# A change to a kernel

A Trainium2 kernel in raw Bass for eight cores. Each change is traced through the code before it is run; then its result is given, and at the end why.

## The inputs

From the reference program:

~~~python
D_MODEL = 1024
BATCH = 32
SEQ = 256
DEPTH = 1
DEC_BATCH = 8
DEC_SEQ = 4096
PAST_LEN = 512
GRID_W = 64
D_RNN = 1024
RNN_HEADS = 16
RNN_HEAD_DIM = D_RNN // RNN_HEADS
CONV_W = 4
CONV_LEFT = 2
LRU_C = 8.0
D_GMLP = 1024
GMLP_GROUPS = 8
GMLP_GROUP_DIM = D_GMLP // GMLP_GROUPS
CHUNK = 128
D_FF = 2816
N_MOD = 9
EPS = 1e-6
IN_COLS = 2 * D_RNN + 2 * D_GMLP + 2 * D_MODEL
IN_SPLITS = (D_RNN, 2 * D_RNN, 2 * D_RNN + D_GMLP, 2 * D_RNN + 2 * D_GMLP,
             2 * D_RNN + 2 * D_GMLP + D_MODEL)
kernel_name = "hybrid_rglru_gmlp_diffusion_step"
def setup_inputs(seed: int = 0) -> dict:
    key = jax.random.key(seed)
    ks = jax.random.split(key, 40)
    nrm = lambda k, shape, s: jax.random.normal(k, shape, jnp.float32) * s
    gain = lambda k, shape: 1.0 + 0.02 * jax.random.normal(k, shape, jnp.float32)
    L = DEPTH
    a0 = jax.random.uniform(ks[18], (L, 2, D_RNN), jnp.float32, 0.9, 0.999)
    return {
        "x_prompt": nrm(ks[0], (BATCH, SEQ, D_MODEL), 1.0),
        "x_sample": nrm(ks[1], (DEC_BATCH, DEC_SEQ, D_MODEL), 1.0),
        "state_rnn_fwd": nrm(ks[2], (DEC_BATCH, DEPTH, D_RNN), 1.0),
        "state_rnn_bwd": nrm(ks[3], (DEC_BATCH, DEPTH, D_RNN), 1.0),
        "c": nrm(ks[4], (DEC_BATCH, D_MODEL), 1.0),
        "c_ctx": nrm(ks[5], (D_MODEL,), 1.0),
        "w_mod": nrm(ks[6], (L, D_MODEL, N_MOD * D_MODEL), D_MODEL ** -0.5),
        "b_mod": nrm(ks[7], (L, N_MOD * D_MODEL), 0.02),
        "norm1": gain(ks[8], (L, D_MODEL)),
        "norm2": gain(ks[9], (L, D_MODEL)),
        "norm3": gain(ks[10], (L, D_MODEL)),
        "ff1_gate": nrm(ks[11], (L, D_MODEL, D_FF), D_MODEL ** -0.5),
        "ff1_up": nrm(ks[12], (L, D_MODEL, D_FF), D_MODEL ** -0.5),
        "ff1_down": nrm(ks[13], (L, D_FF, D_MODEL), D_FF ** -0.5),
        "w_in": nrm(ks[14], (L, D_MODEL, IN_COLS), D_MODEL ** -0.5),
        "conv_w": nrm(ks[15], (L, CONV_W, D_RNN), CONV_W ** -0.5),
        "conv_b": nrm(ks[16], (L, D_RNN), 0.02),
        "w_r": nrm(ks[17], (L, 2, RNN_HEADS, RNN_HEAD_DIM, RNN_HEAD_DIM), RNN_HEAD_DIM ** -0.5),
        "b_r": nrm(ks[19], (L, 2, D_RNN), 0.02),
        "w_i": nrm(ks[20], (L, 2, RNN_HEADS, RNN_HEAD_DIM, RNN_HEAD_DIM), RNN_HEAD_DIM ** -0.5),
        "b_i": nrm(ks[21], (L, 2, D_RNN), 0.02),
        "lam": jnp.log(a0 / (1.0 - a0)),
        "gmlp_norm": gain(ks[22], (L, D_GMLP)),
        "w_s": nrm(ks[23], (L, GMLP_GROUPS, CHUNK, CHUNK), CHUNK ** -0.5),
        "b_s": gain(ks[24], (L, GMLP_GROUPS, CHUNK)),
        "w_br": nrm(ks[25], (L, D_RNN, D_MODEL), D_RNN ** -0.5),
        "w_bg": nrm(ks[26], (L, D_GMLP, D_MODEL), D_GMLP ** -0.5),
        "w_out": nrm(ks[27], (L, D_MODEL, D_MODEL), D_MODEL ** -0.5),
        "ff2_gate": nrm(ks[28], (L, D_MODEL, D_FF), D_MODEL ** -0.5),
        "ff2_up": nrm(ks[29], (L, D_MODEL, D_FF), D_MODEL ** -0.5),
        "ff2_down": nrm(ks[30], (L, D_FF, D_MODEL), D_FF ** -0.5),
        "norm_f": gain(ks[31], (D_MODEL,)),
    }
~~~

## The kernel

This version passes the check below. Parts that the changes do not touch are left out, as marked.

~~~python
import contextlib
import math
import numpy as np
import concourse.bass as bass
import concourse.mybir as mybir
from concourse.bass_utils import run_bass_kernel_spmd
F32 = mybir.dt.float32
BF16 = mybir.dt.bfloat16
I32 = mybir.dt.int32
AF = mybir.ActivationFunctionType
ALU = mybir.AluOpType
D = 1024
DFF = 2816
NJ = DFF // 128
NT = 10
EPS = 1e-6
# ... lines 17 to 22 stand in the diff
    def __init__(self, vb, f):
        self.vb = vb
        self.f = f
    def get(self):
        return self.f(self.vb.b)
class VB:
# ... lines 29 to 33 left out
def res(x):
    return x.get() if isinstance(x, Lazy) else x
class Prog:
    ENG = ("pe", "act", "dve", "pool", "sp")
    def __init__(self):
        self.ops = []
# ... lines 40 to 43 left out
        self.first = False
        self.groups = {}
    def add(self, eng, emit, reads=(), writes=(), dma=False, dur=0.1, tbl=None, cost=0.0, vbs=()):
        i = len(self.ops)
        deps = set()
        lw = self.last_w
        rd = self.readers
        for k in reads:
            j = lw.get(k)
            if j is not None:
                deps.add(j)
        for k in writes:
            j = lw.get(k)
            if j is not None:
                deps.add(j)
            r = rd.get(k)
            if r:
                deps.update(r)
        deps.discard(i)
        for k in reads:
            r = rd.get(k)
            if r is None:
                r = rd[k] = []
            r.append(i)
        for k in writes:
            lw[k] = i
            rd[k] = []
        for v in vbs:
            v.left += 1
        g = self.grp if eng == "act" and tbl is not None else None
        if g is not None:
            n = self.groups.setdefault(g, [0, 0])
            n[1] += 1
            if self.first:
# ... lines 78 to 84 stand in the diff
        left = [0] * n
        for i, op in enumerate(ops):
            left[i] = len(op["deps"])
            for d in op["deps"]:
                succ[d].append(i)
        ready = {e: [] for e in self.ENG}
        rt = [0.0] * n
# ... lines 92 to 103 left out
        def at(e, i):
# ... lines 105 to 122 left out
        while len(order) < n:
# ... lines 124 to 141 left out
            t0, e = best
# ... lines 143 to 161 left out
            dur = op["dur"]
# ... lines 163 to 171 left out
            for v in opens(op):
                banks.sort()
                _, v.b, prev = banks.pop(0)
                if prev is not None:
                    op["deps"].update(prev.users)
            end = t0 + dur
            free[e] = end
            if op["dma"]:
                st = max(end, dma_free)
                dma_free = st + op["cost"]
                end = dma_free + dma_lat
            for v in op["vbs"]:
                v.left -= 1
                v.users.append(i)
                if v.left == 0:
                    banks.append((end + lat, v.b, v))
            order.append(i)
# ... lines 189 to 196 stand in the diff
            newpos[i] = p
        out = []
        for i in order:
            op = ops[i]
            op["deps"] = {newpos[d] for d in op["deps"]}
            out.append(op)
        self.ops = out
        self.end = max(free.values())
    def build(self, nc, stack, dma_ring):
        ops = self.ops
        n_dma = {e: 0 for e in self.ENG}
        dma_ops = {e: [] for e in self.ENG}
        for i, op in enumerate(ops):
            if op["dma"]:
# ... lines 211 to 221 left out
        for i, op in enumerate(ops):
# ... lines 223 to 225 left out
            for d in sorted(op["deps"], reverse=True):
# ... lines 227 to 237 left out
                waits.append(d)
# ... lines 239 to 266 left out
        def run(engname, eng):
            for i, op in enumerate(ops):
                if op["eng"] != engname:
                    continue
                for d in op["waits"]:
                    sem, val, _ = ops[d]["sig"]
                    eng.wait_ge(sem, val)
# ... lines 274 to 277 left out
            if engname in dsem:
                n = n_dma[engname]
                K = dma_ring[engname]
                for j in range(min(n, K)):
                    last_n = ((n - 1 - j) // K) * K + j
                    eng.wait_ge(dsem[engname][j], 16 * (last_n // K + 1))
# ... lines 284 to 298 left out
def build_nc():
    nc = bass.Bass("TRN2", target_bir_lowering=False)
    P = Prog()
    def din(name, shape):
        return nc.dram_tensor(name, list(shape), F32, kind="ExternalInput").ap()
    def dout(name, shape):
        return nc.dram_tensor(name, list(shape), F32, kind="ExternalOutput").ap()
    def dscr(name, shape, dt):
        return nc.dram_tensor(name, list(shape), dt, kind="Internal").ap()
    xin = din("xin", [NT, 128, 4096])
    vecs = din("vecs", [128, 256])
    gvb_d = din("gvb", [128, D])
    bs_d = din("bs", [1, D])
# ... lines 312 to 316 left out
    PIECES = {"mod": (18, 4096), "gu1": (11, 4096), "wd1": (8, 2816), "wx": (2, 4096), "wg": (2, 4096),
              "wv": (2, 4096), "wu": (2, 4096), "f1": (4, 4096), "f2": (4, 4096), "wo": (2, 4096),
              "gu2": (11, 4096), "wd2": (8, 2816)}
    WSRC = {k: din("w_" + k, [n, 128, m]) for k, (n, m) in PIECES.items()}
    WSCR = {k: dscr("s_" + k, [n, 128, m], BF16) for k, (n, m) in PIECES.items() if k != "mod"}
# ... lines 322 to 328 left out
    with contextlib.ExitStack() as top:
        INFO = {}
        cur = [16640]
        def al(name, shape, dt, at=None):
            n = int(np.prod(shape[1:])) * (2 if dt == BF16 else 4)
            off = cur[0] if at is None else at
            if at is None:
                cur[0] += (n + GR - 1) // GR * GR
            h = nc.alloc_sbuf_tensor_at(name, list(shape), dt, offset=off)
            INFO[h[:].name] = (off, 2 if dt == BF16 else 4)
            return h
        PS = top.enter_context(nc.psum_tensor("PS", [128, 8, 512], F32))
        psname = PS[:].name
        def keys(ap):
            if isinstance(ap, Lazy):
                return [("vb", ap.vb.i)]
            st = ap.ap
            row = st[0][0]
            lo = hi = ap.offset % row
# ... lines 348 to 355 left out
        def ks(*aps):
            out = []
            for a in aps:
                if a is not None and not isinstance(a, (int, float)):
                    out.extend(keys(a))
            return out
        def vbs(*aps):
            return tuple({a.vb.i: a.vb for a in aps if isinstance(a, Lazy)}.values())
        def cols(ap):
            ap = ap.f(0) if isinstance(ap, Lazy) else ap
            n = 1
            for _, m in ap.ap[1:]:
                n *= m
            return n
# ... lines 370 to 373 left out
        def bank(v):
            return Lazy(v, lambda b: PS[:, b, :])
        def bankc(v, lo, hi):
            return Lazy(v, lambda b: PS[:, b, lo:hi])
        def mm(out, pairs, rd, start=True, stop=True, claim=(), before=None):
            def emit(e):
                n = len(pairs)
                ins = None
                o = res(out)
                for i, (l, rh) in enumerate(pairs):
                    ins = e.matmul(o, lhsT=l, rhs=rh, start=(start and i == 0), stop=(stop and i == n - 1))
                return ins
            P.add("pe", emit, ks(*rd) + ([("vo", before.i)] if before else []), ks(out, *claim) + [("vo", out.vb.i)], dur=len(pairs) * max(0.064, 0.000421 * cols(out)), vbs=vbs(out))
        TSET = {AF.Silu: 1, AF.Tanh: 3, AF.Gelu_apprx_tanh: 2, AF.Exp: 4, AF.Ln: 4, AF.Square: 7, AF.Copy: 7, AF.Identity: 7,
                AF.Sigmoid: 8, AF.Sin: 1}
        def act(out, in_, func, bias=None, scale=None, accum=None, claim=()):
            def emit(e):
                kw = {}
                if bias is not None:
                    kw["bias"] = bias
                if scale is not None:
                    kw["scale"] = scale
                if accum is not None:
                    kw["accum_out"] = accum
                return e.activation(out=out, in_=res(in_), func=func, **kw)
            P.add("act", emit, ks(in_, bias, scale), ks(out, accum, *claim), dur=0.17 + 0.00085 * cols(out) + (0.1 if bias is not None else 0.0),
                  tbl=TSET[func], vbs=vbs(in_))
        def tt(eng, out, in0, in1, op):
            P.add(eng, lambda e: e.tensor_tensor(out=out, in0=res(in0), in1=res(in1), op=op), ks(in0, in1), ks(out),
# ... lines 403 to 418 stand in the diff
        def dcost(ap, scale):
            sz = 2 if ap.dtype == BF16 else 4
            n = 1
            for _, m in ap.ap:
                n *= m
            return n * sz * scale / DMABW
        def ld(eng, out, in_, r=(), cast=False):
            P.add(eng, lambda e: e.dma_start(out=out, in_=in_), list(r), ks(out), dma=True, dur=ISSUE[eng],
                  cost=dcost(out, 2.6 if cast else 1.0))
        def st(eng, out, in_, w=()):
            P.add(eng, lambda e: e.dma_start(out=out, in_=in_), ks(in_), list(w), dma=True, dur=ISSUE[eng], cost=dcost(in_, 1.0))
        XG = [al("XG%d" % i, [128, 8, 512], F32) for i in range(2)]
        XM = al("XM", [128, 8, 512], BF16)
        HM = al("HM", [128, 8, 512], BF16)
        YG = al("YG", [128, 8, 512], BF16)
        ZB = al("ZB", [128, 8, 512], BF16)
        SQ = al("SQ", [128, 8, 512], BF16)
        NW = 4
        WR = [al("WR%d" % i, [128, 4096], BF16) for i in range(NW)]
        off = lambda t: INFO[t[:].name][0]
        hoff = [cur[0], cur[0] + NJ * 1024]
# ... lines 440 to 442 left out
        UT = [al("UT%d" % i, [128, 512], F32, at=hoff[0] + 8192 + 2048 * i) for i in range(4)]
        soff = cur[0]
        cur[0] = soff + 25344
        class Pool:
            def __init__(self, tag, spec):
                self.r = {}
                for nm, (n, cols, dt, at) in spec.items():
                    sz = cols * (2 if dt == BF16 else 4)
                    self.r[nm] = [al("%s%s%d" % (tag, nm, i), [128, cols], dt, at=at + sz * i) for i in range(n)]
                self.i = {nm: 0 for nm in spec}
            def get(self, nm):
                i = self.i[nm]
                self.i[nm] = i + 1
                return self.r[nm][i % len(self.r[nm])]
# ... lines 457 to 475 stand in the diff
        NTMP = 4
        TMP = [al("TMP%d" % i, [128, 512], F32) for i in range(NTMP)]
        BD = al("BD", [128, 2, 2, 8, 128], BF16)
        GVB = al("GVB", [128, D], F32)
        WST = al("WST", [128, 8, 128], BF16)
        BSH = al("BSH", [2, 8, 128], BF16)
# ... lines 482 to 499 left out
        XRC = al("XRC", [128, 8, 4], F32)
# ... lines 501 to 503 left out
        SB2 = al("SB2", [128, 8, 2], BF16)
        tcnt = [0]
        def temp():
            t = TMP[tcnt[0] % NTMP]
            tcnt[0] += 1
            return t
        def cond(t):
            return 0 if t < 8 else 1
        def sh_ap(c_, k, m):
            return MOD[:, c_, 3 * k * 8 + m:3 * k * 8 + m + 1]
# ... lines 514 to 536 stand in the diff
                        for kc in range(8):
                            ins = e.matmul(PS[:, b.b, (4 * h + m) * 2:(4 * h + m) * 2 + 2],
# ... lines 539 to 545 stand in the diff
                k = i // 3
                if i % 3 == 1:
                    stt(NS[:, c_, k, :], MOD[:, c_, 8 * i:8 * i + 8], 1.0, VT[:, R_N1 + 8 * k:R_N1 + 8 * k + 8], ALU.add, ALU.mult)
                elif i % 3 == 2:
                    ts("dve", GH[:, c_, k, :], MOD[:, c_, 8 * i:8 * i + 8], 0.5, None, ALU.mult)
        def norm_sq(xg, hh):
            act(SQ[:, 4 * hh:4 * hh + 4, :], xg[:, 4 * hh:4 * hh + 4, :], AF.Square)
        def norm_mm():
            b = nb()
            mm(bank(b), [(ONES[:], SQ[:, m, :]) for m in range(8)], [SQ[:], ONES[:]])
            return b
        def norm_rs(b, rs):
            act(rs[:], bank(b), AF.Ln, bias=EPSC[:, 0:1], scale=1.0 / D)
            act(rs[:], rs[:], AF.Exp, scale=-0.5)
# ... lines 560 to 573 left out
        def ff_gu(which, tiles, first):
            hold = {}
            def step(j):
# ... lines 577 to 580 left out
                for (xm, h) in tiles:
# ... lines 582 to 584 left out
                    sg = temp()
                    for (b, a) in ((bg, 0), (bu, 1)):
                        mm(bank(b), [(wv[:, a, kc, jj * 128:(jj + 1) * 128], xm[:, kc, :]) for kc in range(8)], [w[:], xm[:]],
                           claim=(sg[:],) if a == 0 else (), before=bg if a == 1 else None)
# ... lines 589 to 610 left out
        def wx_keys(i):
            return [("W", "wx", i, q) for q in range(4)]
        def wx_slice(pl, c, first):
            sl = pl.get("WX")
            i, q = c // 4, c % 4
            src = slice(q * 1024, (q + 1) * 1024)
            if first:
                ld("pool", sl[:], WSRC["wx"][i][:, src], cast=True)
                st("sp", WSCR["wx"][i][:, src], sl[:], [("W", "wx", i, q)])
            else:
                ld("sp", sl[:], WSCR["wx"][i][:, src], [("W", "wx", i, q)])
# ... lines 622 to 654 stand in the diff
            xc, xcb = xcv
            dc = 8 * d + c
            th = pl.get("TH")
            ti = pl.get("TI")
            spans = [(0, 512)] + ([(512, 513)] if W > 512 else [])
            for lo, hi in spans:
                for kind, dst, hb in ((0, th, HBR), (1, ti, HBI)):
                    b = nb()
                    mm(bankc(b, 0, hi - lo), [(BD[:, d, kind, c, :], xcb[:, s0 + lo:s0 + hi])],
                       [BD[:, d, kind, c, :], xcb[:, s0 + lo:s0 + hi]])
                    act(dst[:, lo:hi], bankc(b, 0, hi - lo), AF.Tanh, bias=hb[:, dc:dc + 1], scale=0.5)
            jobs[(p, c, d)] = dict(th=th, ti=ti, W=W, xc=xc[:, s0:s0 + W], dc=dc)
        def ix(j):
            W = j["W"]
            stt(j["ti"][:, 0:W], j["ti"][:, 0:W], 1.0, j["xc"], ALU.add, ALU.mult)
        def ex1(pl, j, g):
            W, dc = j["W"], j["dc"]
            A = j["th"][:, 0:W]
            j["bb"] = pl.get("BB")
            P.grp, P.first = g, True
            act(A, A, AF.Exp, bias=L4[:, dc:dc + 1], scale=L4[:, dc:dc + 1], claim=(j["bb"][:, 0:W],))
            P.grp, P.first = None, False
            j["g"] = g
            stt(j["bb"][:, 0:W], A, 0.99999994, A, ALU.min, ALU.mult)
        def ex2(j):
            B = j["bb"][:, 0:j["W"]]
# ... lines 681 to 683 left out
        def ex3(j):
            B = j["bb"][:, 0:j["W"]]
# ... lines 686 to 688 left out
        def bx(j):
            W = j["W"]
# ... lines 691 to 694 left out
        def scan_f(p, c, j):
            bb, A, W, h = j["bb"], j["th"], j["W"], j["ti"]
# ... lines 697 to 707 left out
        def scan_b(p, c, j):
            bb, A, h = j["bb"], j["th"], j["ti"]
# ... lines 710 to 719 left out
        def yr(c, jb, hf, g):
            bb = jb["ti"][:, 0:512]
            tt("dve", bb, bb, hf, ALU.add)
            tt("dve", g[:, c, :], g[:, c, :], bb, ALU.mult)
        clock = [0.0]
        def weave(main, sides):
# ... lines 726 to 728 left out
            t0 = clock[0]
# ... lines 730 to 743 left out
        tk8 = lambda t: t[:].rearrange("p a b -> p (a b)")
        def ld_x(t, xg):
            ld("sp", tk8(xg), xin[t])
# ... lines 747 to 773 left out
        def gr_steps(Ts, first):
            held = {}
            def step(T, c):
# ... lines 777 to 781 left out
                hm = T["hm"]
# ... lines 783 to 785 left out
        def v_steps(Ts, first):
            held = {}
            def step(T, n):
                if "w" not in held:
                    held["w"] = [piece("wv", 0, first), piece("wv", 1, first)]
                hm, vn = T["hm"], T["vn"]
# ... lines 792 to 808 left out
        def u_steps(Ts, first):
# ... lines 810 to 812 left out
            def um(T, g):
# ... lines 814 to 819 left out
                hm = T["hm"]
# ... lines 821 to 823 left out
            def mix(T, g):
                b = nb()
                vn = T["vn"]
                def emit(e):
# ... lines 828 to 844 left out
        def f_steps(loop, Ts, first):
            held = {}
            kind = "f1" if loop == 1 else "f2"
            def step(T, f):
# ... lines 849 to 851 left out
                hm, m2 = T["hm"], T["m2"]
# ... lines 853 to 858 left out
                src = T["yg"] if loop == 1 else T["gg"]
# ... lines 860 to 863 left out
                else:
                    m1 = temp()
                    stt(m1[:], ta[:], 1.0, bank(bo), ALU.add, ALU.mult)
                    tt("dve", T["yg"][:, f, :], m1[:], m2[:, f, :], ALU.add)
            return [(3.5, lambda T=T, f=f: step(T, f)) for f in range(8) for T in Ts]
        def out_steps(Ts, first):
            held = {}
            def step(T, m):
                if m % 4 == 0 and m not in held:
                    held[m] = held[m + 1] = held[m + 2] = held[m + 3] = piece("wo", m // 4, first)
                w = held[m]
                xg = T["xg"]
                o = (m % 4) * 1024
                b = nb()
                mg = T["yg"]
                mm(bank(b), [(w[:, o + kc * 128:o + (kc + 1) * 128], mg[:, kc, :]) for kc in range(8)], [w[:], mg[:]])
                stt(xg[:, m, :], bank(b), GH[:, cond(T["t"]), 1, m:m + 1], xg[:, m, :], ALU.mult, ALU.add)
# ... lines 881 to 887 stand in the diff
        memset("dve", LNH[:], math.log(0.5))
        memset("dve", EPSC[:], EPS)
        for c_ in range(2):
            act(SB2[:, :, c_], VT[:, 8 * c_:8 * c_ + 8], AF.Silu)
        sg_ = TMP[0][:, 0:16]
        act(sg_, VT[:, R_LAM:R_LAM + 16], AF.Sigmoid)
        act(LL[:], sg_, AF.Ln)
# ... lines 895 to 916 stand in the diff
        P.add("pool", lambda e: e.iota(RI[:], [[1, 64]], base=0, channel_multiplier=0), (), ks(RI[:]))
        cp("dve", QF, QI[:])
        cp("dve", RV, RI[:])
        act(FR, QF, AF.Exp, scale=-math.log(10000.0) / 256.0)
        for q2 in range(2):
            ts("dve", ANG[:, q2, :], RV, FR[:, q2:q2 + 1], None, ALU.mult)
        ts("dve", ANG[:, 2:4, :], ANG[:, 0:2, :], math.pi / 2, None, ALU.add)
        ts("dve", TQ, ANG, 1.0 / (2 * math.pi), 0.5, ALU.mult, ALU.add)
        cp("dve", KI[:], TQ)
        cp("dve", KF, KI[:])
        tt("dve", CM, KF, TQ, ALU.is_gt)
        tt("dve", KF, KF, CM, ALU.subtract)
        stt(ANG, KF, -2 * math.pi, ANG, ALU.mult, ALU.add)
        ts("dve", ANG, ANG, 3.14159, -3.14159, ALU.min, ALU.max)
        act(TAB[:], ANG, AF.Sin)
        for m in range(8):
            norm_apply(8, XG[0], 0, RS[0], XM, m)
# ... lines 934 to 939 stand in the diff
            lob = al("BSLO", [1, D], BF16, at=INFO[lo[:].name][0])
            tt("dve", lob[:], GVB[0:1, :], hi, ALU.subtract)
            st("sp", BSHS[0:1, :], hi, ["BSHS0"])
            st("sp", BSHS[1:2, :], lob[:], ["BSHS1"])
        def consts():
            ld("sp", BSH[:].rearrange("o g p -> o (g p)"), BSHS[:, :], ["BSHS0", "BSHS1"])
            ld("sp", GVB[:], gvb_d[:, :])
            ld("pool", WST[:].rearrange("p g q -> p (g q)"), wst_d[:, :])
            for d in range(2):
# ... lines 949 to 962 stand in the diff
            norm_apply(8, XG[0], 1, RS[0], HM, m)
        st_xa("sp", 8, XG[0])
# ... lines 965 to 1002 stand in the diff
            norm_rs(norm_mm(), RS[1])
# ... lines 1004 to 1018 stand in the diff
        ld_xa(8, XG[1])
        main = f_steps(2, Ts, True) + out_steps(Ts, True)
        sides = [(56.5, lambda: ld_xa(9, XG[0])), (56.6, lambda: ld("sp", tk8(XM), XM3[2], [("XM3", 2)]))]
        sides += [(72, lambda: st("pool", XB[0], tk8(XG[1]), [("XB", 0)]))]
        weave(main, sides)
        def n1_sides(t, xg, tl):
            r = [(tl, lambda: ld_x(t, xg))]
            for m in range(8):
                r.append((50 + 1.4 * m, lambda m=m: pos_add(t, xg, m)))
            r += norm_sides(t, 0, xg, RS[0], XM, 62, 66, 70, 77, 2.2)
            return r
        for A in range(8):
            xg = XG[A % 2]
            xo = XG[1 - A % 2]
            p = A - 1
            main = ff_gu(1, [(XM, H[0])], False) + ff_d(1, [(A, xg, H[0])], False)
# ... lines 1035 to 1041 stand in the diff
                sides = norm_sides(p, 1, xo, RS[1], HM, None, 0.1, 5, 6, 1.4)
                sides += [(0.2, lambda p=p, xo=xo: st_xa("pool", p, xo)), (18, lambda p=p: st_hm(p, HM))]
                held = {}
                def fconv(p, c, held):
                    if c % 4 == 0:
                        slot = held["w"] = WR[wcnt[0] % NW]
                        wcnt[0] += 1
                        ld("sp", slot[:], WSCR["wx"][c // 4], wx_keys(c // 4))
                    conv(PF, p, c, HM, held["w"], (c % 4) * 1024, J)
                    a, n, s0 = win(p)
                    st("pool", XCS[c][:, a:a + n], J[(p, c)][0][:, s0:s0 + n], [("XC", c, p)])
                def fscan(p, c):
                    j = J[(p, c, 0)]
# ... lines 1055 to 1057 left out
                    st("pool", HFS[c][:, a:a + n], j["ti"][:, s0:s0 + n], [("HF", c, p)])
                def fe1(p, c):
                    j = J[(p, c, 0)]
                    ex1(PF, j, (p, GF(p, c), 0 if (p, c, 1) not in J else 1))
                    ex2(j)
                    ex3(j)
                for c in range(8):
                    t0 = 19 + 5.6 * c
                    sides += [(t0, lambda p=p, c=c, held=held: fconv(p, c, held)),
# ... lines 1067 to 1072 stand in the diff
                sides += [(30, lambda: ld("sp", tk8(YG), XM3[1], [("XM3", 1)])), (60, lambda: ld("sp", tk8(XG[0]), XB[0], [("XB", 0)])),
                          (77, lambda: ld("sp", tk8(XM), XM3[0], [("XM3", 0)]))]
            sides.append((100, lambda xg=xg: norm_sq(xg, 0)))
            weave(main, sides)
        T7 = TC(7, 0, HM, YG, ZB, XG[0])
        T6 = TC(6, 0, HM, YG, ZB, XG[1])
        Ts = {t: TC(t, 0, HM, YG, ZB, XG[(7 - t) % 2]) for t in range(8)}
        T7, T6 = Ts[7], Ts[6]
        main = (ff_gu(2, [(XM, H[0]), (YG, H[1])], True) + ff_d(2, [(8, XG[0], H[0]), (9, XG[1], H[1])], True)
                + v_steps([T7], False) + u_steps([T7], False) + f_steps(1, [T7], False) + f_steps(2, [T7], False)
                + out_steps([T7], False) + v_steps([T6], False) + u_steps([T6], False) + gr_steps([T6], False))
        sides = norm_sides(7, 1, XG[1], RS[1], HM, None, 0.1, 7, 8, 1.4)
        sides += [(0.2, lambda: st_xa("sp", 7, XG[1])), (30, lambda: ld("sp", tk8(XG[1]), XB[1], [("XB", 1)]))]
# ... lines 1086 to 1110 left out
        for c in range(8):
            t0 = 36 + 22 * c
# ... lines 1113 to 1123 left out
        def b_ldxc(p, c):
            xc = PF.get("XC")
# ... lines 1126 to 1137 left out
        def b_gate(p, c):
            xc, xcb = J[(p, c)]
# ... lines 1140 to 1151 left out
        for A in range(7, -1, -1):
# ... lines 1153 to 1155 left out
            if A >= 1:
                B = A - 1
                T = Ts[B]
                main += f_steps(1, [T], False) + f_steps(2, [T], False) + out_steps([T], False)
                for c in range(8):
                    t0 = 6 + 8.3 * c
                    sides += [(t0 - 10, lambda B=B, c=c: b_ldxc(B, c)), (t0, lambda B=B, c=c: b_gate(B, c)),
                              (t0 + 7.5, lambda B=B, c=c: ix(J[(B, c, 1)])),
                              (74 + 4.5 * c, lambda B=B, c=c: b_ldhf(B, c)),
                              (77 + 4.5 * c, lambda B=B, c=c: b_e1(B, c)), (82.5 + 4.5 * c, lambda B=B, c=c: b_scan(B, c))]
                sides.append((40, lambda B=B, T=T: ld_xa(B, T["xg"])))
                sides += norm_sides(B, 2, T["xg"], RS[1], XM, 178, 186, 190, 193, 2.2)
                if A >= 2:
                    C = A - 2
# ... lines 1170 to 1176 stand in the diff
    f = lambda a: np.ascontiguousarray(np.asarray(a, dtype=np.float32))
    x_prompt, x_sample = f(inputs["x_prompt"]), f(inputs["x_sample"])
    c, c_ctx = f(inputs["c"]), f(inputs["c_ctx"])
    sf, sbw = f(inputs["state_rnn_fwd"]), f(inputs["state_rnn_bwd"])
    g = lambda n: f(inputs[n])[0]
    def kn(w):
# ... lines 1183 to 1218 left out
    for kind, nm in enumerate(("w_r", "w_i")):
# ... lines 1220 to 1250 left out
def kernel(**inputs):
    maps = make_in_maps(inputs)
    nc = build_nc()
    res = run_bass_kernel_spmd(nc, maps, core_ids=list(range(8)))
# ... lines 1255 to 1266 left out
~~~

## The check

Each version is built for the chip and then run in the instruction-level simulator with its race detector on. The run must end, and the outputs must be finite and agree with the reference within bounds. A version can fail by a data race, a semaphore race, a deadlock, NaN or inf, wrong values, a read of memory that it has not written, or a refusal by the build. The simulator fills memory that was never written with NaN and refuses most reads of bytes that still belong to an earlier tile.

## Change 1, to the kernel above

~~~diff
--- before.py
+++ after.py
@@ -17,6 +17,7 @@
 GR = 32
 DMABW = 270000.0
 SWITCH_BIAS = 6.0
+PE_LAT = 0.15
 R_C0, R_C1, R_BMOD, R_N1, R_N2, R_N3, R_NF = 0, 8, 16, 88, 96, 104, 112
 R_CW, R_CB, R_BR, R_BI, R_LAM, R_SF, R_SB = 128, 160, 168, 184, 200, 216, 224
 class Lazy:
@@ -78,7 +79,7 @@
                 n[0] += 1
         self.ops.append(dict(eng=eng, emit=emit, dma=dma, deps=deps, dur=dur, tbl=tbl, cost=cost, vbs=vbs, t=self.now, i=i,
                              grp=g, first=g is not None and self.first))
-    def schedule(self, nbanks, lat, dma_lat, switch, bias):
+    def schedule(self, nbanks, lat, pe_lat, dma_lat, switch, bias):
         ops = self.ops
         n = len(ops)
         succ = [[] for _ in range(n)]
@@ -189,8 +190,9 @@
             op["sim"] = (t0, end)
             for j in succ[i]:
                 left[j] -= 1
-                if rt[j] < end + lat:
-                    rt[j] = end + lat
+                w = end + (pe_lat if ops[j]["eng"] == "pe" and op["eng"] != "pe" else lat)
+                if rt[j] < w:
+                    rt[j] = w
                 if left[j] == 0:
                     unlock(j)
         for p, i in enumerate(order):
@@ -403,16 +405,16 @@
                   dur=0.15 + 0.00104 * cols(out), vbs=vbs(in0, in1))
         def ts(eng, out, in0, s1, s2, op0, op1=None):
             if op1 is None:
-                P.add(eng, lambda e: e.tensor_scalar(out=out, in0=in0, scalar1=s1, scalar2=None, op0=op0), ks(in0, s1), ks(out),
-                      dur=0.15 + 0.0008 * cols(out))
+                P.add(eng, lambda e: e.tensor_scalar(out=out, in0=res(in0), scalar1=s1, scalar2=None, op0=op0), ks(in0, s1), ks(out),
+                      dur=0.15 + 0.0008 * cols(out), vbs=vbs(in0))
             else:
-                P.add(eng, lambda e: e.tensor_scalar(out=out, in0=in0, scalar1=s1, scalar2=s2, op0=op0, op1=op1),
-                      ks(in0, s1, s2), ks(out), dur=0.15 + 0.0008 * cols(out))
+                P.add(eng, lambda e: e.tensor_scalar(out=out, in0=res(in0), scalar1=s1, scalar2=s2, op0=op0, op1=op1),
+                      ks(in0, s1, s2), ks(out), dur=0.15 + 0.0008 * cols(out), vbs=vbs(in0))
         def stt(out, in0, scalar, in1, op0, op1):
             P.add("dve", lambda e: e.scalar_tensor_tensor(out=out, in0=res(in0), scalar=scalar, in1=res(in1), op0=op0, op1=op1),
                   ks(in0, scalar, in1), ks(out), dur=0.18 + 0.0011 * cols(out), vbs=vbs(in0, in1))
         def cp(eng, out, in_):
-            P.add(eng, lambda e: e.tensor_copy(out=out, in_=in_), ks(in_), ks(out), dur=0.12 + 0.0005 * cols(out))
+            P.add(eng, lambda e: e.tensor_copy(out=out, in_=res(in_)), ks(in_), ks(out), dur=0.12 + 0.0005 * cols(out), vbs=vbs(in_))
         def memset(eng, ap, val):
             P.add(eng, lambda e: e.memset(ap, val), (), ks(ap), dur=0.1 + 0.0005 * cols(ap))
         ISSUE = {"sp": 0.08, "act": 0.08, "pool": 0.9}
@@ -457,19 +459,17 @@
         o = hoff[1]
         PF = Pool("F", {"TH": (8, 520, F32, o), "TI": (8, 520, F32, o + 16640), "BB": (3, 520, F32, o + 33280),
                         "XC": (3, 520, F32, o + 39520), "XCB": (2, 528, BF16, o + 45760), "HF": (3, 512, F32, o + 39520)})
-        PF.r["XR"] = PF.r["BB"]
-        PF.i["XR"] = 0
         assert o + 47872 <= cur[0]
         sq = off(SQ)
         PD = Pool("D", {"TH": (4, 520, F32, soff), "TI": (4, 520, F32, soff + 8320), "BB": (3, 520, F32, soff + 16640),
                         "XC": (2, 520, F32, sq), "XCB": (2, 528, BF16, sq + 4160), "WX": (1, 1024, BF16, soff + 22912)})
-        PD.r["XR"] = PD.r["BB"]
-        PD.i["XR"] = 0
         x0, x1 = off(XG[0]), off(XG[1])
         PC = Pool("C", {"TH": (4, 520, F32, soff), "TI": (4, 520, F32, soff + 8320), "BB": (4, 520, F32, soff + 16640),
-                        "XC": (4, 520, F32, x1), "XCB": (4, 528, BF16, x1 + 8320), "XR": (2, 520, F32, x0 + 8192),
-                        "WX": (1, 1024, BF16, x1 + 12544)})
-        PC.r["WX"].append(al("CWX1", [128, 1024], BF16, at=x0 + 12416))
+                        "XC": (3, 520, F32, x0 + 8192), "XCB": (1, 528, BF16, x0 + 14432), "WX": (3, 1024, BF16, hoff[1] + 16384)})
+        PC.r["XC"].append(al("CXC3", [128, 520], F32, at=hoff[0] + 16384))
+        PC.r["WX"].append(al("CWX3", [128, 1024], BF16, at=hoff[0] + 18464))
+        PC.r["XCB"].append(al("CXCB1", [128, 528], BF16, at=hoff[0] + 20512))
+        PC.r["XCB"] += [al("CXCB%d" % (2 + i), [128, 528], BF16, at=x1 + 1056 * i) for i in range(2)]
         G9 = al("G9", [128, 8, 512], BF16, at=x0)
         XGT = al("XGT", [128, 8, 512], F32, at=soff)
         RS = [al("RS%d" % i, [128, 512], F32) for i in range(2)]
@@ -514,23 +514,45 @@
         def vt(r):
             return VT[:, r:r + 1]
         wcnt = [0]
+        STQ = []
+        stc = [0]
         def piece(kind, idx, first=False):
             slot = WR[wcnt[0] % NW]
             wcnt[0] += 1
             n = PIECES[kind][1]
-            if first:
+            if first and STQ:
+                for q in range(2):
+                    z = slice(q * n // 2, (q + 1) * n // 2)
+                    sg = STQ[stc[0] % len(STQ)]
+                    stc[0] += 1
+                    ld("sp", sg[:, 0:n // 2], WSRC[kind][idx][:, z])
+                    cp("dve", slot[:, z], sg[:, 0:n // 2])
+                if kind != "mod":
+                    st("pool", WSCR[kind][idx], slot[:, 0:n], [("W", kind, idx)])
+            elif first:
                 ld("pool", slot[:, 0:n], WSRC[kind][idx], cast=True)
                 if kind != "mod":
                     st("sp", WSCR[kind][idx], slot[:, 0:n], [("W", kind, idx)])
             else:
                 ld("sp", slot[:, 0:n], WSCR[kind][idx], [("W", kind, idx)])
             return slot
-        def precast(kind, idx):
-            P.add("pool", lambda e: e.dma_start(out=WSCR[kind][idx], in_=WSRC[kind][idx]), [], [("W", kind, idx)], dma=True)
-        def mod_group(i):
+        def mod_group(i, slots=None, stage=None):
             b = nb()
             for h in range(2):
-                w = piece("mod", 2 * i + h, True)
+                if slots is None:
+                    w = piece("mod", 2 * i + h, True)
+                else:
+                    w = slots[h]
+                    if stage is None:
+                        ld("pool", w[:], WSRC["mod"][2 * i + h], cast=True)
+                    else:
+                        ld("sp", stage[h][:], WSRC["mod"][2 * i + h])
+                        for q in range(2):
+                            z = slice(2048 * q, 2048 * q + 2048)
+                            if q == 0:
+                                cp("dve", w[:, z], stage[h][:, z])
+                            else:
+                                act(w[:, z], stage[h][:, z], AF.Copy)
                 def emit(e, w=w, h=h):
                     ins = None
                     for m in range(4):
@@ -539,7 +561,7 @@
                                            lhsT=w[:, kc * 512 + m * 128:kc * 512 + (m + 1) * 128], rhs=SB2[:, kc, :],
                                            start=(kc == 0), stop=(kc == 7))
                     return ins
-                P.add("pe", emit, ks(w[:], SB2[:]), ks(bank(b)), dur=2.1, vbs=(b,))
+                P.add("pe", emit, ks(w[:], SB2[:]), ks(bank(b)), dur=1.1, vbs=(b,))
             for c_ in range(2):
                 pv = Lazy(b, lambda q, c_=c_: PS[:, q, 0:16].rearrange("p (r c) -> p r c", c=2)[:, :, c_])
                 tt("dve", MOD[:, c_, 8 * i:8 * i + 8], pv, VT[:, R_BMOD + 8 * i:R_BMOD + 8 * i + 8], ALU.add)
@@ -622,33 +644,31 @@
             return sl, 0
         def conv(pl, p, c, hm, w, o, jobs):
             b = nb()
-            mm(bank(b), [(w[:, o + kc * 128:o + (kc + 1) * 128], hm[:, kc, :]) for kc in range(8)], [w[:, o:o + 1024], hm[:]])
-            xr = pl.get("XR")
             xc = pl.get("XC")
             xcb = pl.get("XCB")
+            mm(bank(b), [(w[:, o + kc * 128:o + (kc + 1) * 128], hm[:, kc, :]) for kc in range(8)], [w[:, o:o + 1024], hm[:]],
+               claim=(xc[:, 0:512],))
             W = width(p)
+            tap = lambda k: vt(R_CW + 8 * k + c)
             if p < 8:
-                if p == 0:
-                    memset("dve", xr[:, 0:3], 0.0)
-                else:
-                    cp("dve", xr[:, 0:3], XRC[:, c, 0:3])
-                act(xr[:, 3:515], bank(b), AF.Copy)
+                act(xc[:, 0:512], bank(b), AF.Identity, bias=vt(R_CB + c), scale=tap(3))
+                if p == 7:
+                    ts("dve", xc[:, 512:513], bankc(b, 511, 512), tap(2), vt(R_CB + c), ALU.mult, ALU.add)
+                for k in (2, 1, 0):
+                    n0 = 3 - k
+                    stt(xc[:, n0:512], bankc(b, 0, 512 - n0), tap(k), xc[:, n0:512], ALU.mult, ALU.add)
+                    if p == 7 and k < 2:
+                        stt(xc[:, 512:513], bankc(b, 510 + k - 1, 510 + k), tap(k), xc[:, 512:513], ALU.mult, ALU.add)
+                    if p > 0:
+                        stt(xc[:, 0:n0], XRC[:, c, k:3], tap(k), xc[:, 0:n0], ALU.mult, ALU.add)
                 if p < 7:
-                    act(XRC[:, c, 0:3], bankc(b, 509, 512), AF.Copy)
-                else:
-                    memset("dve", xr[:, 515:516], 0.0)
-                src = [xr[:, k:k + W] for k in range(4)]
-                dst = xc[:, 0:W]
+                    cp("dve", XRC[:, c, 0:3], bankc(b, 509, 512))
             else:
-                x3 = xr[:, 0:518].rearrange("p (s l) -> p s l", l=259)
-                memset("dve", x3[:, :, 0:2], 0.0)
-                memset("dve", x3[:, :, 258:259], 0.0)
-                act(x3[:, :, 2:258], Lazy(b, lambda q: PS[:, q, :].rearrange("p (s l) -> p s l", l=256)), AF.Copy)
-                src = [x3[:, :, k:k + 256] for k in range(4)]
-                dst = xc[:, 0:512].rearrange("p (s l) -> p s l", l=256)
-            ts("dve", dst, src[0], vt(R_CW + c), vt(R_CB + c), ALU.mult, ALU.add)
-            for k in range(1, 4):
-                stt(dst, src[k], vt(R_CW + 8 * k + c), dst, ALU.mult, ALU.add)
+                act(xc[:, 0:512], bank(b), AF.Identity, bias=vt(R_CB + c), scale=tap(2))
+                x3 = xc[:, 0:512].rearrange("p (s l) -> p s l", l=256)
+                for k, lo, hi in ((1, 1, 256), (0, 2, 256), (3, 0, 255)):
+                    stt(x3[:, :, lo:hi], Lazy(b, lambda q, k=k, lo=lo, hi=hi: PS[:, q, :].rearrange("p (s l) -> p s l", l=256)[:, :, lo + k - 2:hi + k - 2]),
+                        tap(k), x3[:, :, lo:hi], ALU.mult, ALU.add)
             act(xcb[:, 0:W], xc[:, 0:W], AF.Copy)
             jobs[(p, c)] = (xc, xcb)
         def gate(pl, p, c, d, xcv, jobs, s0=0, W=512):
@@ -881,7 +901,6 @@
             return [(1.75, lambda T=T, m=m: step(T, m)) for T in Ts for m in range(8)]
         ld("sp", VT[:], vecs[:, :])
         ld_x(8, XG[0])
-        ld("sp", GVB[0:1, :], bs_d[:, :])
         memset("dve", ONES[:], 1.0)
         memset("dve", NEGH[:], -0.5)
         memset("dve", ONEC[:], 1.0)
@@ -895,22 +914,26 @@
         ts("dve", L4[:], LL[:], 4.0, None, ALU.mult)
         ts("dve", HBR[:], VT[:, R_BR:R_BR + 16], 0.5, None, ALU.mult)
         ts("dve", HBI[:], VT[:, R_BI:R_BI + 16], 0.5, None, ALU.mult)
-        mod_group(0)
-        mod_group(1)
-        ld("pool", tk8(XG[1]), xin[9])
+        STG = [al("STG%d" % i, [128, 4096], F32, at=hoff[0] + 16384 * i) for i in range(4)]
+        MS = [al("MS%d" % i, [128, 4096], BF16, at=off(t)) for i, t in enumerate((XM, YG, HM, ZB))]
+        mod_group(0, MS[0:2], STG[0:2])
+        mod_group(1, MS[2:4], STG[2:4])
+        for nm, at in (("0", off(BD)), ("1", off(GVB)), ("2", soff + 16384), ("3", off(HM))):
+            STQ.append(al("STQ" + nm, [128, 2048], F32, at=at))
+        ld_x(9, XG[1])
         for i in range(2):
             norm_sq(XG[i], 0)
             norm_sq(XG[i], 1)
             norm_rs(norm_mm(), RS[i])
-        QI = al("QI", [128, 2], I32, at=hoff[0])
-        SCR = al("SCR", [128, 2048], F32, at=hoff[0] + 4096)
+        QI = al("QI", [128, 2], I32, at=off(WST))
+        SCR = al("SCR", [128, 1280], F32, at=off(BD))
         QF = SCR[:, 0:2]
         FR = SCR[:, 32:34]
-        RI = al("RI", [128, 64], I32, at=hoff[0] + 128)
+        RI = al("RI", [128, 64], I32, at=off(WST) + 128)
         RV = SCR[:, 64:128]
         ANG = SCR[:, 256:512].rearrange("p (a b) -> p a b", b=64)
         TQ = SCR[:, 512:768].rearrange("p (a b) -> p a b", b=64)
-        KI = al("KI", [128, 4, 64], I32, at=hoff[0] + 1024)
+        KI = al("KI", [128, 4, 64], I32, at=off(WST) + 512)
         KF = SCR[:, 768:1024].rearrange("p (a b) -> p a b", b=64)
         CM = SCR[:, 1024:1280].rearrange("p (a b) -> p a b", b=64)
         P.add("pool", lambda e: e.iota(QI[:], [[128, 2]], base=0, channel_multiplier=1), (), ks(QI[:]))
@@ -934,6 +957,7 @@
         for m in range(8):
             norm_apply(9, XG[1], 0, RS[1], YG, m)
         def bsh():
+            ld("sp", GVB[0:1, :], bs_d[:, :])
             hi = BSH[0:1, :, :].rearrange("o g p -> o (g p)")
             cp("dve", hi, GVB[0:1, :])
             lo = TMP[0]
@@ -949,14 +973,17 @@
                 ld("pool", BD[:, d].rearrange("p a c n -> p (a c n)"), bd_d[d])
         T8 = TC(8, 0, HM, YG, ZB, XG[1])
         T9 = TC(9, 1, XM, SQ, G9, XG[0])
-        sides = [(20, bsh), (60, lambda: ld_x(0, XGT)), (150, consts),
-                 (62, lambda: mod_group(2)), (120, lambda: mod_group(3)), (165, lambda: mod_group(4))]
+        sides = [(60, lambda: ld_x(0, XGT)),
+                 (45, lambda: mod_group(2)), (100, lambda: mod_group(3)), (140, lambda: mod_group(4))]
         for m in range(8):
             sides.append((90 + 2 * m, lambda m=m: pos_add(0, XGT, m)))
         sides += norm_sides(0, 0, XGT, RS[0], ZB, 108, 112, 118, 122, 3)
         sides.append((150, lambda: st("sp", XM3[2], tk8(ZB), [("XM3", 2)])))
-        sides.append((205, lambda: norm_sq(XG[0], 0)))
+        sides += [(205, lambda: norm_sq(XG[0], 0))]
         weave(ff_gu(1, [(XM, H[0]), (YG, H[1])], True) + ff_d(1, [(8, XG[0], H[0]), (9, XG[1], H[1])], True), sides)
+        STQ.clear()
+        bsh()
+        consts()
         norm_sq(XG[0], 1)
         norm_rs(norm_mm(), RS[0])
         for m in range(8):
@@ -965,38 +992,47 @@
         J = {}
         def GF(p, c):
             return c // 2
-        def c_front(c):
-            w, o = wx_slice(PC, c, True)
-            for T in (T8, T9):
+        WXH = {}
+        def c_front(k):
+            T = (T8, T9)[k % 2]
+            for c in (2 * (k // 2), 2 * (k // 2) + 1):
+                if k % 2 == 0:
+                    WXH[c] = wx_slice(PC, c, True)
+                w, o = WXH[c]
                 conv(PC, T["t"], c, T["hm"], w, o, J)
-        def c_gates(c):
+        def kk(k):
+            return 8 + k % 2, (2 * (k // 2), 2 * (k // 2) + 1)
+        def c_gates(k):
+            t, cs = kk(k)
             for d in range(2):
-                for T in (T8, T9):
-                    gate(PC, T["t"], c, d, J[(T["t"], c)], J)
-        def jobs(c):
-            return [J[(t, c, d)] for d in range(2) for t in (8, 9)]
-        def c_ix(c):
-            for j in jobs(c):
+                for c in cs:
+                    gate(PC, t, c, d, J[(t, c)], J)
+        def jobs(k):
+            t, cs = kk(k)
+            return [J[(t, c, d)] for d in range(2) for c in cs]
+        def c_ix(k):
+            for j in jobs(k):
                 ix(j)
-        def c_e1(c):
-            for j in jobs(c):
-                ex1(PC, j, ("C", c))
-        def c_e2(c):
-            for j in jobs(c):
+        def c_e1(k):
+            for j in jobs(k):
+                ex1(PC, j, ("C", k))
+        def c_e2(k):
+            for j in jobs(k):
                 ex2(j)
-            for j in jobs(c):
+            for j in jobs(k):
                 ex3(j)
-        def c_scan(c):
-            for j in jobs(c):
+        def c_scan(k):
+            t, cs = kk(k)
+            for j in jobs(k):
                 bx(j)
-            for t in (8, 9):
+            for c in cs:
                 scan_f(t, c, J[(t, c, 0)])
-            for t in (8, 9):
+            for c in cs:
                 scan_b(t, c, J[(t, c, 1)])
-        def c_yr(c):
-            for T in (T8, T9):
-                t = T["t"]
-                yr(c, J[(t, c, 1)], J[(t, c, 0)]["ti"][:, 0:512], T["gg"])
+        def c_yr(k):
+            t, cs = kk(k)
+            for c in cs:
+                yr(c, J[(t, c, 1)], J[(t, c, 0)]["ti"][:, 0:512], (T8, T9)[k % 2]["gg"])
         def n9():
             norm_sq(XG[1], 0)
             norm_sq(XG[1], 1)
@@ -1004,15 +1040,15 @@
             for m in range(8):
                 norm_apply(9, XG[1], 1, RS[1], XM, m)
             st_xa("sp", 9, XG[1])
-        sides = [(0, n9), (15, lambda: c_front(0)), (26, lambda: c_gates(0)), (30, lambda: c_ix(0))]
+        sides = [(2, n9), (1, lambda: c_front(0)), (9, lambda: c_gates(0)), (13, lambda: c_ix(0))]
         for c in range(8):
-            t0 = 34 + 22 * c
+            t0 = 17 + 22 * c
             sides += [(t0, lambda c=c: c_e1(c)), (t0 + 3.5, lambda c=c: c_e2(c)), (t0 + 9, lambda c=c: c_scan(c)),
                       (t0 + 12, lambda c=c: c_yr(c))]
             if c < 7:
                 sides += [(t0 + 3, lambda c=c: c_front(c + 1)), (t0 + 13, lambda c=c: c_gates(c + 1)),
                           (t0 + 18, lambda c=c: c_ix(c + 1))]
-        sides += [(100, lambda: mod_group(5)), (165, lambda: mod_group(6)), (215, lambda: mod_group(7))]
+        sides += [(100, lambda: mod_group(5)), (150, lambda: mod_group(6)), (180, lambda: mod_group(7))]
         Ts = [T8, T9]
         main = gr_steps(Ts, True) + v_steps(Ts, True) + u_steps(Ts, True) + f_steps(1, Ts, True)
         weave(main, sides)
@@ -1035,7 +1071,7 @@
             if A == 0:
                 sides = norm_sides(8, 2, XG[1], RS[0], HM, 0.1, 0.2, 4, 6, 1.2) + norm_sides(9, 2, XG[0], RS[1], ZB, 4.1, 4.2, 8, 16, 1.2)
                 sides += [(17, lambda: st("pool", XM3[0], tk8(HM), [("XM3", 0)])), (26, lambda: st("pool", XM3[1], tk8(ZB), [("XM3", 1)])), (0.1, lambda: st("pool", XB[1], tk8(XG[0]), [("XB", 1)])),
-                          (28, lambda: ld_x(0, XG[0])), (30, lambda: mod_group(8))]
+                          (28, lambda: ld_x(0, XG[0]))]
                 for m in range(8):
                     sides.append((40 + 1.2 * m, lambda m=m: pos_add(0, XG[0], m)))
             else:
@@ -1067,6 +1103,8 @@
                               (t0 + 7.9, lambda p=p, c=c: gate(PF, p, c, 0, J[(p, c)], J)),
                               (t0 + 12.9, lambda p=p, c=c: ix(J[(p, c, 0)])),
                               (77 + 4.5 * c, lambda p=p, c=c: fe1(p, c)), (82.5 + 4.5 * c, lambda p=p, c=c: fscan(p, c))]
+            if A == 3:
+                sides.append((40, lambda: mod_group(8)))
             if A < 7:
                 sides += n1_sides(A + 1, xo, 30)
             else:
@@ -1170,7 +1208,7 @@
                     sides.append((170.5, lambda C=C: ld_hm(C)))
                     main += v_steps([Ts[C]], False) + u_steps([Ts[C]], False) + gr_steps([Ts[C]], False)
             weave(main, sides)
-        P.schedule(8, 0.1, 2.0, 1.3, SWITCH_BIAS)
+        P.schedule(8, 0.1, PE_LAT, 2.0, 1.3, SWITCH_BIAS)
         P.build(nc, top, {"sp": 16, "act": 4, "pool": 16, "pe": 1, "dve": 1})
     return nc
 def make_in_maps(inputs):
~~~

### Trace

1. The diff, hunk by hunk.
- `PE_LAT`, `schedule`: a different latency estimate for PE successors.
- `ts`, `cp`: accept Lazy PSUM operands, register `vbs`.
- Pools: `XR` removed; PC's XC, XCB, WX move to x0, x1, hoff[0], hoff[1].
- `piece`: staged fp32 load into `STQ`, DVE cast into `WR`; `precast` removed.
- `mod_group`: optional `slots`, `stage`; groups 0, 1 use `STG`, `MS`.
- `conv`: taps read the PSUM bank directly; ACT writes xc, DVE accumulates; XRC written by DVE.
- GVB row load moves into `bsh`; QI, RI, KI move to WST, SCR to BD.
- `bsh`, `consts` after the first weave; `STQ.clear()`.
- C phase: job k covers tile 8+k%2 and channels 2(k//2), +1; new times.
- `mod_group(8)` moves to A == 3.

2. Dependencies come from `keys`, which appears to use the `INFO` offset with granule `GR = 32`; its body is left out. Aliased SBUF tensors therefore are taken to share byte keys. A PSUM access has key `("vb", i)`: `mm` writes it, `act`, `ts`, `stt`, `cp` read it. In `add`, a read depends only on `lw.get(k)`; two readers get no edge from the vb key.

3. Is there a PSUM read-read overlap of ACT and DVE in `conv`? The Trainium skill, PSUM — Partial Sum Buffer, says any two engines on one bank and quadrant collide, ScalarE read against VectorE read included. Readers of bank b, case p < 8:
- ACT: `act(xc[:, 0:512], bank(b), AF.Identity, ...)`, writes xc bytes 0..2047.
- `stt(xc[:, n0:512], bankc(...), tap(k), xc[:, n0:512])` reads xc written by ACT: RAW edge, ordered after ACT.
- `cp("dve", XRC[:, c, 0:3], bankc(b, 509, 512))` for p < 7: for p > 0 it writes XRC, read by `stt(xc[:, 0:n0], XRC...)`, which reads xc after ACT; WAR chain orders it after ACT.
- p == 0: no stt reads XRC. The cp reads vb (edge to mm only) and writes XRC[:, c]. Its first writer is this cp; nothing ties it to ACT.

4. Follow p == 0, c = 0, in A = 1. After mm, ACT's `act` and DVE's `cp` both become ready. The stts wait on ACT. The scheduler reorders (`self.ops = out`), picking from `ready` lists, so the cp, ready at mm end, can be placed ahead of the three stts, which are ready only after ACT's 0.17+0.435+0.1 = 0.7 us plus latency. If DVE is free then, the cp is issued with a wait on PE alone, and reads columns 509..511 of bank b while ACT reads 0..511, all 128 partitions. If the cp lands behind a stt, the DVE queue (strict FIFO, per the same PSUM page) and the stt's wait on ACT separate them. The pick rule is left out; eight channels give eight chances.

5. Case p == 7: `ts("dve", xc[:, 512:513], bankc(b, 511, 512), tap(2), ...)`. It writes bytes 2048..2051 of xc. XC slots are 520×4 = 2080 = 65×32 bytes, PD's from `sq = off(SQ)`, a multiple of 32, so byte 2048 starts a new granule; ACT's keys end at 2047. No edge between this ts and ACT: reads are vb, VT; write is a granule ACT does not touch. It is added directly after the act and is the first DVE op of the conv in program order, so any order that keeps trace order or readiness puts it before the stts. It waits on mm and on old users of that granule. ACT waits on mm. Both read bank b unordered: a read-read bank conflict between two engines. In the passing code both PSUM readers in `conv` were `act`, one engine. Whether the p == 7 conv uses this function is in left-out lines 1086 to 1123, but `if p == 7` branches exist only for it, and the old code had the same case.

6. Does the checker count a read-read pair? The check names a PSUM bank conflict among data races; the skill makes reads against reads an error. Elsewhere in printed passing code: `ff_gu` uses separate banks bg, bu; `mod_group` reads by DVE only; `norm_rs` by ACT only. The `claim` on mm ties only the xc[0:512] slot to PE. Nothing printed closes steps 4 and 5.

7. Values in `conv`. Old p < 8: xr[3+i] = ps[i], out[i] = Σ tap k · ps[i+k−3]. New: tap 3 with ps[i]; k with n0 = 3−k: xc[n0+j] += tap k · ps[j], matching; xc[0:n0] uses XRC[k:3], old xr[i+k], matching. Column 512: tap 2·ps[511], tap 1·ps[510] (`510+1-1`), tap 0·ps[509], tap 3·0. Correct. p ≥ 8: old out[i] = Σ tap k · ps[i+k−2]; new k=1 lo 1 reads 0..254; k=0 reads 0..253; k=3 reads 1..255. Correct. Each stt has at most one PSUM input, which is legal.

8. Staging. STG: 4×16384 = 65536 bytes from hoff[0]; H takes 2×22528 = 45056, then soff holds 25344, total 70400. Fits. MS[0] = XM, MS[1] = YG, MS[2] = HM, MS[3] = ZB, each 8192 bytes; overwritten later under byte keys. STQ tiles are 8192 bytes: STQ0 is BD (8192); STQ1 covers GVB 4096, WST 2048, BSH 2048 = 8192; STQ2 at soff+16384 ends at 24576 < 25344 and lies past XGT (16384); STQ3 is HM. n//2 is 2048 or 1408. SCR (5120 in BD) and QI, RI, KI (to WST+1536) are all traced before the first weave's pieces. HM is rewritten after the weave; BD, GVB, WST, BSH are loaded by `bsh`, `consts` after `STQ.clear()`. Each is written before read.

9. PC layout. XC at x0+8192..14432, XCB0 to 15488 < 16384; G9 uses x0..8192. CXC3 hoff[0]+16384..18464, CWX3 to 20512, CXCB1 to 21568 ≤ 22528. WX at hoff[1]+16384..22528. The vn and m2 placements are left out. CXCB2, 3 overlay XG[1] columns 0..527. XCB order: front(0) at time 1 takes slots 0, 1; n9 at time 2 reads XG[1] and stores it; front(1) at 20 takes slots 2, 3, after n9 in trace. Closed by those times. front(0) uses HM, written before the weave; front(1) uses XM from n9.

10. Rotation. XC 4 slots, 2 per front: front(k+2) at t0+25 reuses slots read by ix(k) long before. WX 4 slots, 2 per even k, reused at k+4. TH, TI 4 per gates: gates(k+1) at t0+13 follows yr(k) at t0+12. Fine.

11. `mod_group(8)` fills GH[:, :, 2], used by ff2 after the A loop; A == 3 precedes it. Group 2 at 45 precedes ff_d; groups 3, 4 precede the mod-1 norm; group 5 precedes `out_steps`; 6, 7 precede A == 0. `WR` rotation with shifted mod times depends on `weave` and step holds, partly left out; group 8 at time 40 takes two of four slots while fconv holds one from time 19 through 41.4: fconv's slot s, mod two, ff_gu pieces about every 7 us: more than three allocations pass between 19 and 35.8, c = 3; at 41.4 a new slot is taken for c = 4, so the first hold ends at 35.8. The second hold starts after the mod pair. Closed.

12. Weighing. Values, layout and order of constants hold. The faults found are unordered ACT and DVE reads of one PSUM bank: possible at p == 0 (the XRC cp), near certain at p == 7 (the ts on column 512). The forecast is a data race reported as a PSUM bank conflict; a pass needs the detector to ignore read-read pairs.

Verdict before the run: it fails with a data race (chance of passing: 35 in 100).

### Result

The version failed with a data race.

~~~text
PsumBankConflict: PSUM bank conflict (core 0): DVE READ(PS) and the earlier Activation READ(PS) both use PSUM bank 3, partitions 0-31, and nothing orders them: the earlier instruction is Activation instruction #479 and engine DVE is only synchronized with Activation instructions through #478.
Prior Instruction I-21205 : ACT Activation out=[dt.float32@FXC0_83_set:[[520, 128], [1, 512]]] in=[dt.float32@PS_set+1536:[[4096, 128], [1, 512]], dt.float32@VT_143_set+160:[[256, 128], [1, 1]], dt.float32@VT_143_set+152:[[256, 128], [1, 1]], 0] func=ActivationFunctionType.Identity  update:S[s_act]++1
Current Instruction I-26271 : DVE TensorCopy out=[dt.float32@XRC_161_set:[[32, 128], [1, 3]]] in=[dt.float32@PS_set+2045:[[4096, 128], [1, 3]]] 
~~~

## Trying a fix

Step 4 found this. `XRC` at offset 0 is c = 0, and VT offsets 160 and 152 are its bias and tap 3. The DVE TensorCopy at PS+2045 reads columns 509 to 511 of bank 3, unordered with Activation #479, which reads PS+1536. Step 5's p == 7 `ts` has the same gap.

~~~diff
--- before.py
+++ after.py
@@ -404,16 +404,16 @@
             P.add(eng, lambda e: e.tensor_tensor(out=out, in0=res(in0), in1=res(in1), op=op), ks(in0, in1), ks(out),
                   dur=0.15 + 0.00104 * cols(out), vbs=vbs(in0, in1))
-        def ts(eng, out, in0, s1, s2, op0, op1=None):
+        def ts(eng, out, in0, s1, s2, op0, op1=None, after=()):
             if op1 is None:
-                P.add(eng, lambda e: e.tensor_scalar(out=out, in0=res(in0), scalar1=s1, scalar2=None, op0=op0), ks(in0, s1), ks(out),
+                P.add(eng, lambda e: e.tensor_scalar(out=out, in0=res(in0), scalar1=s1, scalar2=None, op0=op0), ks(in0, s1, *after), ks(out),
                       dur=0.15 + 0.0008 * cols(out), vbs=vbs(in0))
             else:
                 P.add(eng, lambda e: e.tensor_scalar(out=out, in0=res(in0), scalar1=s1, scalar2=s2, op0=op0, op1=op1),
-                      ks(in0, s1, s2), ks(out), dur=0.15 + 0.0008 * cols(out), vbs=vbs(in0))
+                      ks(in0, s1, s2, *after), ks(out), dur=0.15 + 0.0008 * cols(out), vbs=vbs(in0))
         def stt(out, in0, scalar, in1, op0, op1):
             P.add("dve", lambda e: e.scalar_tensor_tensor(out=out, in0=res(in0), scalar=scalar, in1=res(in1), op0=op0, op1=op1),
                   ks(in0, scalar, in1), ks(out), dur=0.18 + 0.0011 * cols(out), vbs=vbs(in0, in1))
-        def cp(eng, out, in_):
-            P.add(eng, lambda e: e.tensor_copy(out=out, in_=res(in_)), ks(in_), ks(out), dur=0.12 + 0.0005 * cols(out), vbs=vbs(in_))
+        def cp(eng, out, in_, after=()):
+            P.add(eng, lambda e: e.tensor_copy(out=out, in_=res(in_)), ks(in_, *after), ks(out), dur=0.12 + 0.0005 * cols(out), vbs=vbs(in_))
         def memset(eng, ap, val):
             P.add(eng, lambda e: e.memset(ap, val), (), ks(ap), dur=0.1 + 0.0005 * cols(ap))
@@ -654,5 +654,5 @@
                 act(xc[:, 0:512], bank(b), AF.Identity, bias=vt(R_CB + c), scale=tap(3))
                 if p == 7:
-                    ts("dve", xc[:, 512:513], bankc(b, 511, 512), tap(2), vt(R_CB + c), ALU.mult, ALU.add)
+                    ts("dve", xc[:, 512:513], bankc(b, 511, 512), tap(2), vt(R_CB + c), ALU.mult, ALU.add, after=(xc[:, 0:512],))
                 for k in (2, 1, 0):
                     n0 = 3 - k
@@ -663,5 +663,5 @@
                         stt(xc[:, 0:n0], XRC[:, c, k:3], tap(k), xc[:, 0:n0], ALU.mult, ALU.add)
                 if p < 7:
-                    cp("dve", XRC[:, c, 0:3], bankc(b, 509, 512))
+                    cp("dve", XRC[:, c, 0:3], bankc(b, 509, 512), after=(xc[:, 0:512],))
             else:
                 act(xc[:, 0:512], bank(b), AF.Identity, bias=vt(R_CB + c), scale=tap(2))
~~~

Declaring `xc[:, 0:512]` as a read gives both DVE accesses an edge to the Activation write, directly or through the `stt` chain, so every read of the bank in `conv` is ordered. The edges run forward in trace order, so they form no cycle, and they add no memory. The schedule shifts a little. The main risk is a second fault that the first hid in later phases, such as the moved `mod_group(8)`; the printed code shows none. Chance of passing: 85 in 100.

The patched version passed the check.

The pass confirms that the added order is enough in the simulator; the patched version was not run on a chip. It cures the fault with a declared dependency on `xc`. It also puts the XRC copy behind the last `stt` tap, so the copy can no longer run ahead of the taps. The p == 7 hunk was not tested alone. `add` still links no two readers of a bank, so any other pair of readers on two engines that no other dependency orders needs an edge.

## Why change 1 failed

The rule is that of the Trainium skill, "PSUM — Partial Sum Buffer": two engines may not touch one bank and quadrant unordered, reads against reads included. Before the change the XRC copy was an `act`, on the same engine as the main read, and the rule is between two engines. By the skill page, a chip whose two reads overlap in time raises `PSUM_COLLISION` and can return wrong data (not run).

The trace in hindsight. Steps 3 and 4 named the reported pair; step 6's doubt is settled, since read-read pairs count. Step 6 is false where it says that the check names a PSUM bank conflict among data races: the printed check lists a data race and names no bank conflict. Step 12 rated p == 0 "possible" and p == 7 "near certain", yet the reported pair is the p == 0 one. The p == 7 conflict itself was never reported in a run; the patched version orders that `ts` behind the `act`. Steps 3, 5 and 12 missed two more bank readers at p == 7: the `stt` ops on `xc[:, 512:513]` for k = 1 and k = 0 depend on that `ts`, not on the `act`, so they had the same gap, and the edge given to the `ts` orders them too.

Step 11 is false: "more than three allocations pass between 19 and 35.8". At its own spacing of 7 us, 16.8/7 is 2.4, and with `NW = 4` a fourth allocation would overwrite the held slot.

Steps 2, 4, 5, 8, 9 and 11 rested on left-out lines: `keys`, the pick rule, the p == 7 call, placements and `weave`.

To carry over. When a change moves a PSUM read to a second engine, check every branch, edge trips included, for a dependency, direct or through other instructions, that orders the two readers of the bank. A tracker that links reads only to the last writer supplies none through the bank itself; it must come from another operand, as it does through `XRC` for 0 < p < 7, or be declared.
